# A change to a kernel

A Trainium2 kernel in raw Bass. Each change is traced through the code before it is run; then its result is given, and at the end why.

## The inputs

From the reference program:

~~~python
D_MODEL = 1024
BATCH = 1
SEQ = 512
DEPTH = 1
EPS = 1e-6
D_MIX = D_MODEL
HG_HEADS = 4
HG_DK = 128
HG_DV = 128
HG_WIDTH = HG_HEADS * HG_DV
HG_CHUNK = 64
NSA_HEADS = 8
NSA_KV_GROUPS = 2
NSA_HD = 64
NSA_WIDTH = NSA_HEADS * NSA_HD
NSA_KV = NSA_KV_GROUPS * NSA_HD
CMP_BLOCK = 32
CMP_STRIDE = 16
CMP_HIDDEN = 256
SEL_BLOCK = 64
N_SEL = 16
WINDOW = 512
Q_BLOCK = 128
ROPE_THETA = 10000.0
N_EXPERTS = 64
TOP_K = 8
N_GROUPS = 8
TOPK_GROUPS = 4
EXPERT_HIDDEN = 256
SHARED_HIDDEN = 256
ROUTED_SCALE = 2.5
EXPERT_BLOCK = 128
IN_SPLITS = (HG_WIDTH,) * 4 + (NSA_WIDTH,) + (NSA_KV,) * 6 + (3 * NSA_HEADS,)
IN_COLS = 4 * HG_WIDTH + NSA_WIDTH + 6 * NSA_KV + 3 * NSA_HEADS
DEPTH_2 = 2
HEAD_DIM = 64
N_Q_HEADS = 8
N_KV_HEADS = 2
ATTN_WIDTH = N_Q_HEADS * HEAD_DIM
KV_WIDTH = N_KV_HEADS * HEAD_DIM
LRU_HEADS = 4
LRU_WIDTH = LRU_HEADS * HEAD_DIM
CONV_GROUPS = 4
CONV_WIDTH = CONV_GROUPS * HEAD_DIM
MIX_WIDTH = ATTN_WIDTH + LRU_WIDTH + CONV_WIDTH
WINDOW_2 = 128
def setup_inputs(seed=0):
    out = dict(first_inputs(seed))
    for name, value in second_inputs(seed + 1).items():
        if name != "x":
            out[name + "_2"] = value
    return out
def setup_inputs(seed=0):
    import zlib
    import numpy as np
    out = dict(_drawn_inputs(seed))
    spreads = {}
    factors = {'norm1_g': 2.745,
     'hg_norm_g': 5.719,
     'cmp_pos_k': 8.0,
     'cmp_b1_k': 44.363,
     'cmp_b1_v': 43.662,
     'attn_sinks_2': 3.595,
     'lru_gate_a_b_2': 25.472,
     'lru_gate_x_b_2': 8.0,
     'g_final_2': 8.108,
     'cmp_pos_v': 6.705,
     'norm2_g': 3.924}
    for name, (base, spread) in spreads.items():
        noise = np.random.default_rng([zlib.crc32(name.encode()), seed]).standard_normal(out[name].shape)
        drawn = base * np.exp(spread * noise) if base else spread * noise
        out[name] = __import__('jax').numpy.asarray(drawn.astype(out[name].dtype))
    for name, factor in factors.items():
        out[name] = (out[name] * factor).astype(out[name].dtype)
    return out
~~~

## The kernel

This version passes the check below. Parts that the changes do not touch are left out, as marked.

~~~python
from contextlib import ExitStack, contextmanager
import numpy as np
import concourse.bass as bass
from concourse import mybir
F32 = mybir.dt.float32
F32R = mybir.dt.float32r
I32 = mybir.dt.int32
U32 = mybir.dt.uint32
BF16 = mybir.dt.bfloat16
ACT = mybir.ActivationFunctionType
ALU = mybir.AluOpType
AX = mybir.AxisListType
P = 128
S = 512
D = 1024
KD = D // P
TT = S // P
EPS = 1e-6
HEADS = 4
N_CMP, CMP_STRIDE, CMP_BLOCK = 31, 16, 32
E, TOPK, GROUPS, TOPG = 64, 8, 8, 4
# ... lines 22 to 25 left out
AHEAD = 6
FT = 22
NEG = -1e30
F0, Q0, KC, VC, KS, KW, VS, VW, NQ0, HI0, G0 = 0, 4, 8, 9, 10, 11, 12, 13, 14, 18, 22
IN_TILES = 26
IN_TILES_2 = 16
VEC_COLS = [
# ... lines 33 to 47 left out
VEC, NVEC = offsets(VEC_COLS)
CON, NCON = offsets(CONST_COLS)
class Chain:
    def __init__(self, eng, sem, base=0):
        self.eng, self.sem, self.base, self.n = eng, sem, base, 0
    def __call__(self, ins):
        self.n += 1
        ins.then_inc(self.sem, 1)
        self.eng.wait_ge(self.sem, self.base + self.n)
# ... lines 57 to 64 left out
    CHUNK = 1024
    def __init__(self, k, w, at, row, b, out, wk, slots=2, name=""):
        self.nc, self.w, self.at, self.row, self.b, self.out = k.nc, w, at, row, b, out
        self.slots, self.wk = slots, wk
        self.dots = k.sb(f"mod{name}_dots", [P, KD])
        self.loaded = [k.sem(f"mod{name}_loaded{s}") for s in range(slots)]
        self.summed, self.finished = k.sem(f"mod{name}_rows_summed"), k.sem(f"mod{name}_finished")
# ... lines 72 to 74 left out
    def load(self, dma, g, pieces):
        for i in pieces:
            dma.wait_ge(self.summed, KD * g + i + 1)
            dma.dma_start(self.wk[:, i % self.slots, :],
                          self.w[bass.ds(KD * g + (KD * self.at + i), 1)].rearrange("a p k -> (a p) k"))\
                .then_inc(self.loaded[i % self.slots], 16)
# ... lines 81 to 94 left out
LOG_EXP = "natural_log_exp_and_others"
# ... lines 96 to 99 left out
        self.loaded = [k.sem(f"loaded{s}") for s in range(2)]
        self.high_done, self.low_done, self.used = k.sems("high_done low_done used")
# ... lines 102 to 104 left out
    def load(self, sp, n, s, src):
        if not (isinstance(n, int) and self.base + n < 2):
            sp.wait_ge(self.low_done, n + self.base - 1)
        dst = self.raw[:, self.slot(s)]
        if len(src.shape) == 3:
            dst = dst.rearrange("p (a n) -> p a n", a=src.shape[1])
        sp.dma_start(dst, src).then_inc(self.loaded[self.slot(s)], 16)
    def split_high(self, act, r, s):
        n, q = 2 * r + s, self.slot(s)
        act.wait_ge(self.loaded[q], 16 * (r + (self.base + s) // 2 + 1))
        if not (isinstance(n, int) and self.base + n < 2):
            act.wait_ge(self.used, n + self.base - 1)
        self.nc.scalar.activation(self.high[:, q], self.raw[:, q], ACT.Copy).then_inc(self.high_done, 1)
    def split_low(self, dve, r, s):
        q = self.slot(s)
        dve.wait_ge(self.high_done, 2 * r + (s + self.base + 1))
        self.nc.vector.tensor_tensor(self.low[:, q], self.raw[:, q], self.high[:, q].bitcast(F32), ALU.subtract)\
            .then_inc(self.low_done, 1)
# ... lines 123 to 127 left out
    def ready(self, pe, r, s):
        pe.wait_ge(self.low_done, 2 * r + (s + self.base + 1))
    def part(self, s, c):
        return self.high[:, self.slot(s), c], self.low[:, self.slot(s), c]
class Root:
    def __init__(self, k, g, scale, sq, ps, made, name="root"):
        self.k, self.nc, self.g, self.scale, self.sq, self.ps, self.made = k, k.nc, g, scale, sq, ps, made
        self.squared, self.paired, self.summed, self.logged, self.rooted = (
            k.sem(f"{name}_{x}") for x in ("squared", "paired", "summed", "logged", "rooted"))
    def before(self, dve):
        if self.scale is None:
            self.nc.vector.tensor_copy(self.k.pre[:], self.g)
        else:
            self.nc.vector.scalar_tensor_tensor(out=self.k.pre[:], in0=self.scale, scalar=1.0, in1=self.g, op0=ALU.add, op1=ALU.mult)
    def square(self, act, n):
        if n == 0:
            self.nc.scalar.preload_act_table_set(LOG_EXP)
        act.wait_ge(self.made, n + 1)
        self.nc.scalar.activation(self.sq[n], self.k.xT[:, n, :], ACT.Square).then_inc(self.squared, 1)
# ... lines 147 to 156 left out
    def sum_each(self, pe):
        for n in range(KD):
            pe.wait_ge(self.squared, n + 1)
            mm = self.nc.tensor.matmul(self.ps, self.k.ones[:], self.sq[n], start=n == 0, stop=n == KD - 1)
        mm.then_inc(self.summed, 5)
    def root(self, act):
        act.wait_ge(self.summed, 5)
        self.nc.scalar.activation(self.k.rstd[:], self.ps, ACT.Ln, bias=self.k.eps[:, 0:1], scale=1.0 / D).then_inc(self.logged, 1)
        act.wait_ge(self.logged, 1)
        self.nc.scalar.activation(self.k.rstd[:], self.k.rstd[:], ACT.Exp, scale=-0.5).then_inc(self.rooted, 1)
def idle_products(k, pe, bank):
    k.nc.tensor.matmul(bank, k.ones[:], k.xT[:, 0, :], start=True, stop=True)
class Apply:
    def __init__(self, k, xn, parts, shift):
        self.k, self.nc, self.xn, self.parts, self.shift = k, k.nc, xn, parts, shift
        self.xn_ready, self.high_done, self.low_done = k.sems("xn_ready h_high h_low")
    def multiply_first(self, pe, banks, part, idle):
        idle_products(self.k, pe, idle)
        mm, (high, low) = self.nc.tensor.matmul, self.parts
# ... lines 176 to 187 left out
    def scalar(self, act):
        for n in range(KD):
            act.wait_ge(self.xn_ready, n + 1)
            self.nc.scalar.activation(self.parts[0][:, n, :], self.xn[n], ACT.Identity, bias=self.shift[:, n:n + 1])\
                .then_inc(self.high_done, 1)
# ... lines 193 to 218 left out
    def split_high(self, nc, act, r, s, j):
        act.wait_ge(self.up_in[s][j], 16 * (r + 1))
        nc.scalar.activation(self.high[:, j].rearrange("p k n -> p (k n)"), self.raw[:, s, j], ACT.Copy).then_inc(self.w_high, 1)
    def split_low(self, nc, dve, r, s, j):
        dve.wait_ge(self.w_high, 4 * r + 2 * s + j + 1)
        nc.vector.tensor_tensor(self.low[:, j].rearrange("p k n -> p (k n)"), self.raw[:, s, j],
                                self.high[:, j].rearrange("p k n -> p (k n)").bitcast(F32), ALU.subtract).then_inc(self.w_low, 1)
# ... lines 226 to 229 left out
class Tables:
# ... lines 231 to 234 left out
        self.block, self.is_here, self.of_block = k.sb("block", [P, TT, E]), k.sb("is_here", [P, TT, E], BF16), k.sb("of_block", [P, TT, 11, E], BF16)
# ... lines 236 to 239 left out
        self.ps = k.psum("table", 1)
        self.here, self.found, self.compared, self.done, self.ready = (
            k.sem(n) for n in ("here", "found", "compared", "table_done", "table_ready"))
# ... lines 243 to 279 left out
    def scale(self, n):
        return self.table[:, bass.ds(n, 1), 2:3].rearrange("p a q -> p (a q)")
class Kernel:
    def __init__(self, nc, t):
        self.nc, self.t = nc, t
        sb = nc.alloc_sbuf_tensor
        self.xT = sb("xT", [P, KD, S], F32)
        self.vec = sb("vec", [P, NVEC], F32)
        self.con = sb("con", [P, NCON], F32)
        self.ones = sb("ones", [P, P], F32)
        self.eps = sb("eps", [P, 1], F32)
        self.mod_first, self.mod_all = sb("mod", [P, 48], F32), sb("mod_all", [P, 144], F32)
        self.mod = self.mod_first
        self.pre = sb("pre", [P, KD], F32)
        self.decay = sb("decay", [P, 4], F32)
        self.lb, self.oml = sb("lb", [P, HEADS], F32), sb("oml", [P, HEADS], F32)
        self.rstd = sb("rstd", [P, S], F32)
        self.c_row = sb("c_row", [P, D], F32)
# ... lines 298 to 301 left out
    def stage(self, name):
        self.stages += 1
        self.tag = f"{name}{self.stages}_"
        with self.nc.cleanup_on_exit():
            yield
    def sem(self, name):
        return self.nc.alloc_semaphore(self.tag + name)
    def sems(self, names):
        return [self.sem(n) for n in names.split()]
    def sb(self, name, shape, dt=F32):
        return self.nc.alloc_sbuf_tensor(self.tag + name, shape, dt)
    def psum(self, name, banks):
        return self.nc.alloc_psum_tensor(self.tag + name + "_psum", [P, banks, S], F32)
    def v(self, name, a=0, b=None):
        lo, hi = VEC[name]
        return self.vec[:, lo + a:(hi if b is None else lo + b)]
# ... lines 318 to 419 stand in the diff
                self.nc.sbuf_tensor(f"h_low_{name}", [P, KD, S], F32R) as low:
            yield high, low
    def mm3(self, out, w, x, start, stop):
        mm = self.nc.tensor.matmul
        mm(out, w[0], x[0], start=start, stop=False)
        mm(out, w[0], x[1], start=False, stop=False)
        return mm(out, w[1], x[0], start=False, stop=stop)
    def feed_forward(self, layer, sub, then, beside=None, late=False):
        nc, m = self.nc, 24 * sub
        w_gu, w_dn = (self.t[f"ffn{1 + sub // 2}_{x}"][layer] for x in ("gu", "dn"))
        with nc.sbuf_tensor(f"sq_f{layer}{sub}", [P, KD, S], F32) as sq:
# ... lines 431 to 433 left out
    def second_mod(self, at, wk, slots=2, name=""):
        return Modulation(self, self.t["w_mod"], at, self.c_row[:], self.v("b_mod"), self.mod_all[:], wk, slots, name)
    def gated_layer(self, h, sq, shift, gate, w_gu, w_dn, then, beside=None, late=False):
        nc, xT, w = self.nc, self.xT, self.weights
        HALF = FT // 2
        ALL = FT + HALF
        next_g, next_scale, next_w = then
        with self.stage("ffn"):
            with nc.sbuf_tensor(self.tag + "scratch", [P, 2 * FT, S], F32) as scratch:
# ... lines 443 to 445 left out
            half = self.sb("half", [P, KD])
            ps = self.psum("ps", 8)
            norm = Apply(self, [scratch[:, n, :] for n in range(KD)], h, shift)
            rounds = 0
            if beside:
                at = CON["cos"][0]
                wk = self.con[:, at:at + 2 * Modulation.CHUNK].rearrange("p (s n) -> p s n", s=2)
                rounds, mod = beside[1], self.second_mod(beside[0], wk)
            gate_ps, silu_done, hid_done, hid_seen, hid_high_done, hid_low_done, half_done, out_done, added = self.sems(
                "gate_products silu_done hidden_done hidden_seen hidden_high_done hidden_low_done half_done out_done added")
            root = Root(self, next_g, next_scale, [sq[:, n, :] for n in range(KD)], ps[:, 0, :], added)
# ... lines 457 to 461 left out
            with nc.Block() as block:
# ... lines 463 to 570 left out
                    def split(r, s):
                        w.split_high(act, r, s)
# ... lines 573 to 598 left out
                def _(pool):
                    def hidden_high(r, s):
                        pool.wait_ge(hid_done, 2 * r + s + 3)
                        pool.sem_inc(hid_seen, 1)
                        nc.gpsimd.tensor_copy(hid_high[:, bass.ds(2 * r + s, 1), :].rearrange("p a t -> p (a t)"), sg[:, s, :])\
                            .then_inc(hid_high_done, 1)
                    in_pairs(pool, FT, hidden_high)
                @block.vector
                def _(dve):
                    dve.sem_inc(hid_done, 2)
                    def split(r, s):
                        w.split_low(dve, r, s)
                    def finish(r, s):
# ... lines 612 to 616 left out
                        part = lambda x: x[:, bass.ds(n, 1), :].rearrange("p a t -> p (a t)")
# ... lines 618 to 655 left out
                    for n in range(KD):
# ... lines 657 to 659 left out
                        nc.vector.scalar_tensor_tensor(out=xT[:, n, :], in0=ps[:, n, :], scalar=half[:, n:n + 1],
                                                       in1=xT[:, n, :], op0=ALU.mult, op1=ALU.add).then_inc(added, 1)
                    dve.sem_inc(w.used, 1)
                    if next_w:
                        w.split_both(dve, ALL + 1)
        w.base += ALL
    def first_mixer(self):
        nc, t, xT = self.nc, self.t, self.xT
        with ExitStack() as ctx:
# ... lines 669 to 678 stand in the diff
            kk, at = kk_at[:, 0:HEADS, :], kk_at[:, HEADS:, :]
            ctx.enter_context(self.stage("mix"))
            mod_rows = self.sb("mod_rows", [P, 2, Modulation.CHUNK])
            ptc, tmp = self.sb("ptc", [P, 2, TT, P]), self.sb("tmp", [P, S])
            wg, wgh, wgl = (self.sb(n, [P, KD, 24], dt) for n, dt in (("wg", F32), ("wg_high", F32R), ("wg_low", F32R)))
            w2, pos, hid = self.sb("w2", [P, 2, 2, 64]), self.sb("pos", [P, 2, 16]), self.sb("hid", [P, 2, 2, 2 * N_CMP])
# ... lines 685 to 690 stand in the diff
            items = [(qt, [(g, j) for g in range(2) for j in js], b) for qt in (3, 2, 1, 0)
# ... lines 692 to 696 left out
            flat = lambda x: x.rearrange("p n t -> p (n t)")
            q = proj[:, Q0:Q0 + HEADS, :]
# ... lines 699 to 733 left out
            (f_done, k_done, mm_done, grown, levels_out, roped, pc_zeroed, cmp_scored, cmp_masked, cmp_exp, cmp_scaled, cmp_turned,
             cmp_copied, hid_done) = self.sems(
                "f_done k_done mm_done grown levels_out roped pc_zeroed cmp_scored cmp_masked cmp_exp cmp_scaled cmp_turned cmp_copied "
                "hid_done")
            v_zeroed = self.sem("v_zeroed")
            (scores, masked, topped, expd, scaled, turned, copied, products, out_high, out_low, rooted, normed, hg_out, hg_high,
             hg_low, out_used, out_done, added) = self.sems(
                "scores masked topped expd scaled turned copied products out_high out_low rooted normed hg_out hg_high hg_low "
                "out_used out_done added")
            mod_a = Modulation(self, t["w_ada"], 2, first_row, self.v("b_ada"), self.mod_first[:], mod_rows[:], 2, "a")
            mod_b = self.second_mod(0, mod_rows[:], 2, "b")
            mod_c = self.second_mod(1, w.raw[:, (OUT + 2) % 2].rearrange("p (s n) -> p s n", s=2), 2, "c")
# ... lines 746 to 752 stand in the diff
                def _(sp):
                    def load(n):
                        if n in RAW:
                            src = t[f"w1_{RAW[n][0]}"][RAW[n][1]]
                        elif n < OUT:
                            src = t["w_in"][PIECE.index(n)]
# ... lines 759 to 770 stand in the diff
                    sp.wait_ge(evacuated, VC + 1)
                    for n in range(2):
                        for g in range(2):
                            rows = slice(64 * g, 64 * g + 64)
                            sp.dma_start(x[0:64, n, g, :], proj[rows, KC + n, 0:S - 16]).then_inc(x_loaded, 16)
                            sp.dma_start(x[64:128, n, g, :], proj[rows, KC + n, 16:S]).then_inc(x_loaded, 16)
                    for n in range(8, ALL - 2):
                        load(n)
                    sp.wait_ge(mod_c.summed, KD + mod_c.slots)
                    for n in range(ALL - 2, ALL):
# ... lines 781 to 786 stand in the diff
                    pool.wait_ge(x_loaded, 128)
                    nc.gpsimd.memset(flat(proj[:, KC:KC + 2, :]), 0.0).then_inc(pc_zeroed, 1)
                    for g in range(2, 4):
                        mod_a.load(pool, g, range(KD))
                    pool.wait_ge(mod_a.summed, 4 * KD + 2)
                    mod_b.load(pool, 0, range(KD))
                    pool.wait_ge(w.low_done, OUT + 1)
                    mod_c.load(pool, 0, range(KD))
                    pool.wait_ge(hg_out, HEADS)
                    mod_d.load(pool, 0, range(KD))
                @block.tensor
                def _(pe):
                    mm, turn_tile = nc.tensor.matmul, nc.tensor.transpose
                    ident = self.c("ident")
                    def free(name):
# ... lines 802 to 818 stand in the diff
                            m.then_inc(tile_done, 1)
                    def gate_tile():
                        pe.wait_ge(wg_low, 1)
                        pe.wait_ge(evacuated, GATES - 2)
# ... lines 823 to 825 left out
                        m.then_inc(tile_done, 1)
                    def level(i):
                        if i == 0:
                            pe.wait_ge(k_done, 1)
                            pe.wait_ge(evacuated, Q0 + 4)
# ... lines 831 to 886 left out
                    def compressed_scores():
                        pe.wait_ge(misc_free, misc["k_cmp"] + 1)
                        pe.wait_ge(evacuated, place(NQ0 + 3) + 1)
                        for qt in range(TT):
                            for g in range(2):
                                rows = slice(64 * g, 64 * g + 64)
                                for j in range(4):
                                    c = qt * P + j * 32
                                    m = mm(ps[:, 3 + g, c:c + N_CMP], proj[rows, NQ0 + j, qt * P:(qt + 1) * P], k_cmp[rows, :],
                                           start=True, stop=True)
                        m.then_inc(cmp_scored, 1)
                    def compressed_turn():
                        pe.wait_ge(cmp_scaled, 1)
                        pe.wait_ge(misc_free, misc["hid_v"] + 1)
                        for g in range(2):
                            for qt in range(TT):
# ... lines 903 to 910 stand in the diff
                    level(1)
# ... lines 912 to 1077 left out
                def _(act):
                    a = nc.scalar.activation
                    def split(n, tiles=0, outs=0):
                        act.wait_ge(w.loaded[n % 2], 16 * (n // 2 + 1))
                        if tiles:
                            act.wait_ge(tile_done, tiles)
                        if outs:
                            act.wait_ge(out_used, outs)
                        a(w.high[:, n % 2], w.raw[:, n % 2], ACT.Copy).then_inc(w.high_done, 1)
# ... lines 1087 to 1093 stand in the diff
                    def blocks_out(i):
                        m = 1 << (i - 1)
                        act.wait_ge(mm_done, i + 1)
                        for lo in range(0, P, 2 * m):
                            ins = a(at_chunks[lo:lo + m, :, lo + m:lo + 2 * m],
                                    ps[lo:lo + m, 3:7, :].rearrange("p b (c t) -> p (b c) t", t=P)[:, :, lo + m:lo + 2 * m], ACT.Copy)
                        ins.then_inc(levels_out, 1)
                    def gelu(n, name):
                        act.wait_ge(misc_done, misc[name] + 1)
                        for half, b in ((0, MISC), (1, 6)):
                            ins = a(hid[:, n, half, :], ps[:, b, 0:2 * N_CMP], ACT.Gelu_apprx_tanh,
                                    bias=self.v("b1_k" if n == 0 else "b1_v")[:, half:half + 1])
                        ins.then_inc(misc_free, 1)
                        act.wait_ge(misc_free, misc[name] + 1)
                        act.sem_inc(hid_done, 1)
# ... lines 1109 to 1124 stand in the diff
                    evacuate(6, scale=P ** -0.5)
                    evacuate(7, scale=P ** -0.5)
# ... lines 1127 to 1234 left out
                def _(dve):
                    v = nc.vector
                    chain = Chain(dve, chain_s)
                    def split(n):
                        if n - 1 in RAW:
                            dve.wait_ge(w.low_done, n)
                        dve.wait_ge(w.high_done, splits.index(n) + 1)
                        v.tensor_tensor(w.low[:, n % 2], w.raw[:, n % 2], w.high[:, n % 2].bitcast(F32), ALU.subtract)\
                            .then_inc(w.low_done, 1)
# ... lines 1244 to 1275 left out
                    def compressed_top():
# ... lines 1277 to 1285 left out
                        v.tensor_tensor(seen, seen, wide(ctop[:]), ALU.subtract).then_inc(cmp_masked, 1)
                    def compressed_scale():
                        dve.wait_ge(cmp_exp, 1)
                        chain(v.tensor_reduce(cden[:], seen, AX.X, ALU.add))
                        chain(v.reciprocal(cfac[:], cden[:]))
                        dve.wait_ge(misc_free, misc["turn_g"] + 1)
                        chain(v.tensor_tensor(cfac[:], cfac[:], gates[:, :, 0:8], ALU.mult))
# ... lines 1293 to 1300 stand in the diff
                    mod_b.free(dve)
                    mod_c.free(dve)
                    mod_d.free(dve)
# ... lines 1304 to 1310 stand in the diff
                    dve.wait_ge(f_done, HEADS)
                    v.tensor_scalar(flat(kk[:]), flat(f), -1.0, 1.0, ALU.mult, ALU.add).then_inc(k_done, 1)
# ... lines 1313 to 1321 left out
                    v.tensor_tensor(flat(q), flat(q), flat(f), ALU.mult).then_inc(grown, 1)
# ... lines 1323 to 1365 left out
                    dve.wait_ge(row_ready, 1)
# ... lines 1367 to 1372 left out
                    rope(NQ0 + 3, "rope_q3")
                    split(16)
# ... lines 1375 to 1380 stand in the diff
                        s = by_head(scores_of(i), i)
                        part = s[:, :, qt * P:(qt + 1) * P]
                        mask = self.c("causal").unsqueeze(1).broadcast_to([P, len(heads), P])
                        v.tensor_tensor(part, part, mask, ALU.add).then_inc(masked, 1)
                        dve.wait_ge(masked, i + 1)
                        v.tensor_reduce(top[:, 4 * i:4 * i + len(heads)], s, AX.X, ALU.max, negate=True).then_inc(topped, 1)
                    def scale(i):
# ... lines 1388 to 1395 left out
                    def out_to_low(qt):
                        dve.wait_ge(out_high, 4 - qt)
                        part = lambda z: z[:, 4:8, qt * P:(qt + 1) * P]
# ... lines 1399 to 1453 left out
    def second_mixer(self, layer, then):
        nc, t, xT, w = self.nc, self.t, self.xT, self.weights
        SLABS, OUTS = IN_TILES_2 // 2, KD // 2
        ALL = SLABS + OUTS
        next_g, next_scale, next_w = then
        STEPS, FIRST = 2 * TT, IN_TILES_2 - 2 * TT
# ... lines 1460 to 1510 left out
                    def first_piece():
                        w.ready(pe, 0, 0)
                        for mm in norm.multiply_first(pe, (ps[:, 0, :], ps[:, 1, :]),
                                                      lambda k, u: w.part(0, slice(k * 2 * P + u * P, k * 2 * P + (u + 1) * P)), ps[:, 2, :]):
                            mm.then_inc(tile_done, 1)
# ... lines 1516 to 1630 left out
                    def split(n):
                        if 2 <= n < SLABS + 2:
                            act.wait_ge(tile_done, 2 * n - 2)
                            act.sem_inc(w.used, 1)
                        w.split_high(act, 0, n)
# ... lines 1636 to 1718 left out
                    def split(n):
                        w.split_low(dve, 0, n)
# ... lines 1721 to 1833 left out
        nc, xT = self.nc, self.xT
# ... lines 1835 to 1839 left out
                def _(dve):
                    for n in range(KD):
                        nc.vector.scalar_tensor_tensor(out=out[:, n, :], in0=xT[:, n, :], scalar=self.pre[:, n:n + 1], in1=self.rstd[:],
                                                       op0=ALU.mult, op1=ALU.mult).then_inc(normed, 1)
                @block.sync
                def _(sp):
                    for n in range(KD):
                        sp.wait_ge(normed, n + 1)
                        sp.dma_start(self.t["out"][n * P:(n + 1) * P, :], out[:, n, :]).then_inc(stored, 16)
                    sp.wait_ge(stored, 16 * KD)
# ... lines 1850 to 1864 left out
        nc, xT, t = self.nc, self.xT, self.t
        M = TT * E
        shift = self.mod[:, 24:32]
# ... lines 1868 to 2064 left out
    def experts(self, hid, hT, wg, even, then, xg, gathered, late_expert, block_expert, used_pairs, weights, tables):
        nc, xT, t, w = self.nc, self.xT, self.t, self.weights
        gate, g = self.mod[:, 40:48], self.v("final_g")
        next_g, next_scale, next_w = then
        R, R_ALWAYS = NBLK // 2, E // 2
        FIRST = R_ALWAYS - AHEAD // 2
        H = KD // 2
        with self.stage("experts"):
            raw = weights.raw
            high, low = weights.high, weights.low
            with nc.sbuf_tensor(self.tag + "acc", [P, TT, D], F32) as acc:
# ... lines 2076 to 2091 left out
            gain, eps2 = self.sb("gain", [P, KD]), self.sb("eps2", [P, 1])
# ... lines 2093 to 2368 left out
                    def split(r, s, j):
                        n = 2 * r + s
                        if isinstance(n, int) and n == 0:
                            return
                        act.wait_ge(gu_done, 2 * n + j - 1)
                        weights.split_high(nc, act, r, s, j)
# ... lines 2375 to 2407 left out
                    def root(i, src, at):
                        act.wait_ge(totals, i + 1)
                        r = self.rstd[:, at]
                        a(r, src, ACT.Ln, bias=eps2[:, 0:1], scale=1.0 / D).then_inc(logged, 1)
                        act.wait_ge(logged, i + 1)
                        a(r, r, ACT.Exp, scale=-0.5)
# ... lines 2414 to 2456 left out
                    def split(r, s, j):
                        weights.split_low(nc, dve, r, s, j)
# ... lines 2459 to 2599 left out
    hq, hf, hi, hgt, nq, kc, vc, ks, vs, kw, vw, ng = (w[:, at[n]:at[n + 1]] for n in range(12))
    fm = np.concatenate([hf, hq, kc, vc, ks, kw, vs, vw, nq[:, PAIRED], hi, hgt], axis=1)
    by_row = lambda w: np.ascontiguousarray(w.T).reshape(-1, P, D)
    a = {"xT": np.ascontiguousarray(i["x"][0].T), "w_ada": by_row(i["w_ada"][0]), "w_in": pair_groups(fm),
         "c_row": np.ascontiguousarray(np.broadcast_to(i["c"], (P, D))), "c_row_2": np.ascontiguousarray(np.broadcast_to(i["c_2"], (P, D))),
         "w_gates": np.ascontiguousarray(ng.reshape(KD, P, 8, 3).transpose(1, 0, 3, 2).reshape(P, KD, 24))}
# ... lines 2606 to 2635 left out
    vecs = {
        "b_ada": i["b_ada"][0], "norm1_g": i["norm1_g"][0], "lb0": i["hg_lb_logits"][0],
        "lb1": i["hg_lb_logits"][1], "hg_norm_g": i["hg_norm_g"][0], "b1_k": i["cmp_b1_k"][0], "b1_v": i["cmp_b1_v"][0],
        "norm2_g": i["norm2_g"][0], "final_g": i["final_g"], "b_mod": i["b_mod_2"], "g_norm": i["g_norm_2"], "conv_w": i["lru_conv_w_2"], "conv_b": i["lru_conv_b_2"],
        "gate_a_b": i["lru_gate_a_b_2"], "gate_x_b": i["lru_gate_x_b_2"], "lam": i["lru_lambda_2"],
        "sc_conv_w": i["sc_conv_w_2"], "g_final": i["g_final_2"],
# ... lines 2642 to 2658 left out
        k.weights = Weights(k)
# ... lines 2660 to 2686 left out
~~~

## The check

Each version is built for the chip and then run in the instruction-level simulator with its race detector on. The run must end, and the outputs must be finite and agree with the reference within bounds. A version can fail by a data race, a semaphore race, a deadlock, NaN or inf, wrong values, a read of memory that it has not written, or a refusal by the build. The simulator fills memory that was never written with NaN and refuses most reads of bytes that still belong to an earlier tile. The race detector takes semaphore waits and drains, with what follows from them, as order. Queue order serves between TensorE's matmuls and transposes, except in the row-tile case below; on another engine it does not order a compute instruction's write after an earlier compute instruction's read, whatever the distance. It also counts as data races, when nothing orders them, two engines on one PSUM bank and 32-partition quadrant, reads included; two matmuls from different row tiles of one tiling mode into one bank and quadrant; and two Pool instructions in which different Q7 cores both read or both write the same 16 partitions, the cores being counted from each operand's start partition. A wait on an engine's compute instruction covers its earlier compute instructions. Most reads of SBUF or PSUM bytes last written under another tensor's name are refused, padding included.

## Change 1, to the kernel above

~~~diff
--- before.py
+++ after.py
@@ -318,102 +318,6 @@
     def c(self, name):
         lo, hi = CON[name]
         return self.con[:, lo:hi]
-    def start(self, next_w, first_row, second_row, row_ready):
-        nc, t, w = self.nc, self.t, self.weights
-        SLOTS, CH = 4, Modulation.CHUNK
-        with self.stage("start"):
-            wk, dots = self.sb("wk", [P, SLOTS, 2, CH]), self.sb("dots", [P, 2 * KD])
-            sq, ps = self.sb("sq", [P, KD, S]), self.psum("ps", 2)
-            e, s2, z, pos = (self.sb(x, [P, 4]) for x in "e s2 z pos".split())
-            loaded, halves = [self.sem(f"loaded{s}") for s in range(SLOTS)], [self.sem(f"half{n}") for n in range(2 * SLOTS)]
-            (vec_loaded, row_loaded, x_loaded, ones_done, there, c_ready, abs_done, lb_sub, lb_done, chain_s, summed) = self.sems(
-                "vec_loaded row_loaded x_loaded ones_done there c_ready abs_done lb_sub lb_done chain summed")
-            root = Root(self, self.v("norm1_g"), self.mod[:, 8:16], [sq[:, n, :] for n in range(KD)], ps[:, 1, :], there)
-            with nc.Block() as block:
-                @block.sync
-                def _(sp):
-                    sp.dma_start(first_row, t["c_row"]).then_inc(row_loaded, 16)
-                    sp.dma_start(self.vec[:], t["vecs"]).then_inc(vec_loaded, 16)
-                    for k in range(SLOTS):
-                        sp.dma_start(wk[:, k], t["w_ada"][k:KD + k + 1:KD].rearrange("a p n -> p a n")).then_inc(loaded[k], 16)
-                    w.load(sp, 0, 0, next_w[0])
-                    sp.dma_start(self.xT[:], t["xT"].rearrange("(n p) t -> p n t", p=P)).then_inc(x_loaded, 16)
-                    for g in range(2):
-                        for k in range(SLOTS, KD):
-                            if g == 0:
-                                sp.wait_ge(summed, 2 * (k - SLOTS) + 2)
-                            sp.dma_start(wk[:, k - SLOTS, g, :], t["w_ada"][KD * g + k]).then_inc(halves[SLOTS * g + k - SLOTS], 16)
-                    w.load(sp, 1, 1, next_w[1])
-                    sp.dma_start(self.c_row[:], t["c_row_2"]).then_inc(second_row, 16)
-                @block.gpsimd
-                def _(pool):
-                    nc.gpsimd.memset(self.eps[:], EPS).then_inc(ones_done, 1)
-                    nc.gpsimd.memset(self.ones[:], 1.0).then_inc(ones_done, 1)
-                @block.scalar
-                def _(act):
-                    act.wait_ge(row_loaded, 16)
-                    nc.scalar.activation(first_row, first_row, ACT.Silu).then_inc(c_ready, 1)
-                    act.wait_ge(vec_loaded, 16)
-                    nc.scalar.activation(e[:], self.v("lam"), ACT.Abs).then_inc(abs_done, 1)
-                    act.wait_ge(abs_done, 1)
-                    nc.scalar.activation(e[:], e[:], ACT.Exp, scale=-1.0).then_inc(abs_done, 1)
-                    act.wait_ge(lb_sub, 1)
-                    nc.scalar.activation(self.lb[:], self.lb[:], ACT.Sigmoid).then_inc(lb_done, 1)
-                    w.split_high(act, 0, 0)
-                    act.wait_ge(x_loaded, 16)
-                    act.sem_inc(there, KD)
-                    for n in range(KD):
-                        root.square(act, n)
-                    act.wait_ge(ones_done, 2)
-                    root.root(act)
-                    act.wait_ge(second_row, 16)
-                    nc.scalar.activation(self.c_row[:], self.c_row[:], ACT.Silu).then_inc(row_ready, 1)
-                @block.vector
-                def _(dve):
-                    chain, v, poly = Chain(dve, chain_s), nc.vector, self.decay
-                    dve.wait_ge(vec_loaded, 16)
-                    v.tensor_tensor(self.lb[:], self.v("lb0"), self.v("lb1"), ALU.subtract).then_inc(lb_sub, 1)
-                    dve.wait_ge(abs_done, 2)
-                    chain(v.tensor_scalar(z[:], e[:], 2.0, None, ALU.add))
-                    chain(v.reciprocal(z[:], z[:]))
-                    chain(v.tensor_tensor(z[:], z[:], e[:], ALU.mult))
-                    chain(v.tensor_tensor(s2[:], z[:], z[:], ALU.mult))
-                    chain(v.tensor_scalar(poly[:], s2[:], 2.0 / 17, 2.0 / 15, ALU.mult, ALU.add))
-                    for n in (13, 11, 9, 7, 5, 3, 1):
-                        chain(v.tensor_tensor(poly[:], poly[:], s2[:], ALU.mult))
-                        chain(v.tensor_scalar(poly[:], poly[:], 2.0 / n, None, ALU.add))
-                    chain(v.tensor_tensor(poly[:], poly[:], z[:], ALU.mult))
-                    chain(v.tensor_scalar(pos[:], self.v("lam"), -1.0, 0.0, ALU.mult, ALU.max))
-                    chain(v.tensor_tensor(poly[:], poly[:], pos[:], ALU.add))
-                    v.tensor_scalar(poly[:], poly[:], -8.0, None, ALU.mult)
-                    dve.wait_ge(lb_done, 1)
-                    v.tensor_scalar(self.oml[:], self.lb[:], -1.0, 1.0, ALU.mult, ALU.add)
-                    dve.wait_ge(c_ready, 1)
-                    def rows(k, g):
-                        x = wk[:, k % SLOTS, g, :]
-                        n = KD * g + k
-                        v.scalar_tensor_tensor(out=x, in0=x, scalar=1.0, in1=first_row, op0=ALU.mult, op1=ALU.mult,
-                                               accum_out=dots[:, n:n + 1]).then_inc(summed, 1)
-                    for k in range(SLOTS):
-                        dve.wait_ge(loaded[k], 16)
-                        for g in range(2):
-                            rows(k, g)
-                    w.split_low(dve, 0, 0)
-                    for g in range(2):
-                        for k in range(SLOTS, KD):
-                            dve.wait_ge(halves[SLOTS * g + k - SLOTS], 16)
-                            rows(k, g)
-                    dve.wait_ge(summed, 2 * KD)
-                    chain(v.tensor_tensor(self.mod[:, 0:16], dots[:], self.v("b_ada", 0, 16), ALU.add))
-                    root.before(dve)
-                @block.tensor
-                def _(pe):
-                    pe.wait_ge(ones_done, 2)
-                    pe.wait_ge(vec_loaded, 16)
-                    pe.wait_ge(loaded[SLOTS - 1], 16)
-                    for _ in range(4):
-                        nc.tensor.matmul(ps[:, 0, 0:NVEC], self.ones[:], self.vec[:], start=True, stop=True)
-                    root.sum_each(pe)
     @contextmanager
     def parts(self, name):
         with self.nc.sbuf_tensor(f"h_high_{name}", [P, KD, S], F32R) as high, \
@@ -669,10 +573,10 @@
             ctx.enter_context(self.stage("pieces"))
             w = self.weights = Weights(self)
             first_row = self.sb("first_row", [P, D])[:]
-            second_row, row_ready = self.sems("second_row row_ready")
-            self.start([t["w_in"][n].rearrange("p k n -> p (k n)") for n in range(2)], first_row, second_row, row_ready)
             tile = lambda name, shape, dt=F32: ctx.enter_context(nc.sbuf_tensor(name, shape, dt))
             with nc.sbuf_tensor("first_high", [P, KD, S], F32R) as hh, nc.sbuf_tensor("first_low", [P, KD, S], F32R) as hl:
+                pass
+            with nc.sbuf_tensor("first_xs", [P, KD, S], F32), nc.sbuf_tensor("first_squares", [P, KD, S], F32) as sq:
                 pass
             h = ctx.enter_context(self.parts("1"))
             proj, kk_at = tile("proj", [P, IN_TILES, S]), tile("kk_at", [P, 2 * HEADS, S])
@@ -685,6 +589,8 @@
             gates, k_cmp, v_cmp = self.sb("gates", [P, TT, 24]), self.sb("k_cmp", [P, N_CMP]), self.sb("v_cmp", [P, 4, P])
             ctop, cden, cfac = (self.sb(n, [P, TT, 8]) for n in ("ctop", "cden", "cfac"))
             dec = self.sb("dec", [P, HEADS * TT])
+            dots, gain = self.sb("dots", [P, 2 * KD]), self.sb("gain", [P, KD])
+            lam_e, lam_s, lam_z, lam_pos = (self.sb(x, [P, 4]) for x in "lam_e lam_s lam_z lam_pos".split())
             ps = self.psum("ps", 8)
             MISC = 7
             bank = lambda b: ps[:, b, :]
@@ -746,7 +652,17 @@
             mod_d = self.second_mod(2, kk_at[:].rearrange("p (s a) n -> p s (a n)", a=2), 4, "d")
             FIRST_BESIDE = 6
             RECURRENT = (11, 13, 15, 16)
-            norm = Apply(self, [proj[:, n, :] for n in range(IN_TILES - KD, IN_TILES)], h, self.mod[:, 0:8])
+            FIRST = 4
+            ROWS = 7
+            row_slots = [flat(proj[:, FIRST + 2 * j:FIRST + 2 * j + 2, :]) for j in range(ROWS)]
+            first_w = kk_at[:].rearrange("p (a m) t -> p a (m t)", a=2).rearrange("p a (k n) -> p a k n", k=KD)
+            hn = [proj[:, n, :] for n in range(IN_TILES - KD, IN_TILES)]
+            first_bank = lambda at_: bank(at_ if at_ < FIRST else at_ % 3)
+            row_in, x_in, first_w_in = ([self.sem(f"{name}{j}") for j in range(n)] for name, n in (("row_in", ROWS), ("x_in", 2), ("first_w_in", 2)))
+            (vec_loaded, c_loaded, ones_done, c_ready, lam_done, lb_sub, lb_done, row_summed, squared, square_sums, first_logged, first_rooted,
+             xn_made, h_made, h_high, h_low, second_row, row_ready) = self.sems(
+                "vec_loaded c_loaded ones_done c_ready lam_done lb_sub lb_done row_summed squared square_sums first_logged first_rooted "
+                "xn_made h_made h_high h_low second_row row_ready")
             root = Root(self, self.v("norm2_g"), self.mod[:, 32:40], [proj[:, n, :] for n in range(NQ0, NQ0 + 8)], bank(out_bank[0]), added)
             with nc.Block() as block:
                 @block.sync
@@ -759,12 +675,37 @@
                         else:
                             src = t["w_out"][n - OUT]
                         w.load(sp, n, n, src.rearrange("p k n -> p (k n)"))
+                    def ada(i):
+                        k, shift = i // 2, i % 2
+                        if i >= ROWS:
+                            sp.wait_ge(row_summed, i - ROWS + 1)
+                        sp.dma_start(row_slots[i % ROWS], t["w_ada"][k if shift else KD + k]).then_inc(row_in[i % ROWS], 16)
+                    def first_weights(half):
+                        ks = slice(4 * half, 4 * half + 4)
+                        for a in range(2):
+                            sp.dma_start(first_w[:, a, ks, :], t["w_in"][a][:, ks, :]).then_inc(first_w_in[half], 16)
+                    sp.dma_start(first_row, t["c_row"]).then_inc(c_loaded, 16)
+                    sp.dma_start(self.vec[:], t["vecs"]).then_inc(vec_loaded, 16)
+                    for i in range(2):
+                        ada(i)
+                    for half in range(2):
+                        sp.dma_start(xT[:, 4 * half:4 * half + 4, :],
+                                     t["xT"][4 * P * half:4 * P * (half + 1)].rearrange("(n p) t -> p n t", p=P)).then_inc(x_in[half], 16)
+                    first_weights(0)
+                    for i in range(2, 12):
+                        ada(i)
+                    first_weights(1)
+                    for i in range(12, 2 * KD):
+                        ada(i)
+                    for n in range(2):
+                        sp.sem_inc(w.loaded[n], 16)
+                    load(2)
                     sp.dma_start(wg[:], t["w_gates"]).then_inc(small_loaded, 16)
                     for n, name in enumerate("kv"):
                         sp.dma_start(w2[:, n], t[f"w2_{name}"]).then_inc(small_loaded, 16)
                         sp.dma_start(pos[:, n], t[f"pos_{name}"]).then_inc(small_loaded, 16)
-                    for n in range(2, 4):
-                        load(n)
+                    load(3)
+                    sp.dma_start(self.c_row[:], t["c_row_2"]).then_inc(second_row, 16)
                     sp.dma_start(self.con[:], t["consts"]).then_inc(con_loaded, 16)
                     for n in range(4, 8):
                         load(n)
@@ -781,6 +722,8 @@
                         load(n)
                 @block.gpsimd
                 def _(pool):
+                    nc.gpsimd.memset(self.eps[:], EPS).then_inc(ones_done, 1)
+                    nc.gpsimd.memset(self.ones[:], 1.0).then_inc(ones_done, 1)
                     for g in range(2):
                         mod_a.load(pool, g, range(KD))
                     nc.gpsimd.memset(v_cmp[:], 0.0).then_inc(v_zeroed, 1)
@@ -802,17 +745,31 @@
                         if misc[name]:
                             pe.wait_ge(misc_free, misc[name])
                         return bank(MISC)
-                    def first_piece():
-                        w.ready(pe, 0, 0)
-                        for m in norm.multiply_first(pe, (bank(0), bank(1)),
-                                                     lambda k, u: w.part(0, slice(k * 2 * P + u * P, k * 2 * P + (u + 1) * P)), bank(2)):
-                            m.then_inc(tile_done, 1)
+                    def first_tiles():
+                        pe.wait_ge(ones_done, 2)
+                        pe.wait_ge(vec_loaded, 16)
+                        for _ in range(4):
+                            mm(bank(6)[:, 0:NVEC], self.ones[:], self.vec[:], start=True, stop=True)
+                        for n in range(KD):
+                            pe.wait_ge(squared, n + 1)
+                            m = mm(bank(MISC), self.ones[:], sq[:, n, :], start=n == 0, stop=n == KD - 1)
+                        m.then_inc(square_sums, 1)
+                        idle_products(self, pe, bank(6))
+                        for k in range(KD):
+                            if k % 4 == 0:
+                                pe.wait_ge(first_w_in[k // 4], 32)
+                            pe.wait_ge(h_made, k + 1)
+                            for i in range(FIRST):
+                                m = mm(bank(i), first_w[:, i // 2, k, (i % 2) * P:(i % 2 + 1) * P], hn[k], start=k == 0, stop=k == KD - 1)
+                                if k == KD - 1:
+                                    m.then_inc(tile_done, 1)
                     def project(i, ks=range(KD)):
                         n, u, at_ = PIECE[i // 2], i % 2, place(i)
                         w.ready(pe, 0, n)
-                        if at_ >= 3:
-                            pe.wait_ge(evacuated, at_ - 2)
+                        pe.wait_ge(evacuated, at_ - 2)
                         for k in ks:
+                            if i == FIRST:
+                                pe.wait_ge(h_low, k + 1)
                             c = slice(k * 2 * P + u * P, k * 2 * P + (u + 1) * P)
                             m = self.mm3(bank(at_ % 3), w.part(n, c), (h[0][:, k, :], h[1][:, k, :]), start=k == 0, stop=k == KD - 1)
                         if KD - 1 in ks:
@@ -903,8 +860,8 @@
                                 m = turn_tile(ps[:, 5 + g, qt * P:(qt + 1) * P], pc[:, qt, 4 * g:4 * g + 4, :].rearrange("p h k -> p (h k)"),
                                               ident)
                         m.then_inc(cmp_turned, 1)
-                    first_piece()
-                    for i in range(2, 9):
+                    first_tiles()
+                    for i in range(FIRST, 9):
                         project(i)
                     level(0)
                     project(9)
@@ -1087,7 +1044,7 @@
                     def evacuate(i, func=ACT.Copy, scale=1.0):
                         at_ = place(i)
                         act.wait_ge(tile_done, at_ + 1)
-                        a(proj[:, i, :], bank(at_ % 3), func, scale=scale).then_inc(evacuated, 1)
+                        a(proj[:, i, :], first_bank(at_), func, scale=scale).then_inc(evacuated, 1)
                     def turned_tile(tile, name):
                         act.wait_ge(misc_done, misc[name] + 1)
                         a(proj[:, tile, :], bank(MISC), ACT.Copy).then_inc(misc_free, 1)
@@ -1109,16 +1066,43 @@
                     def copy_misc(out, name, cols):
                         act.wait_ge(misc_done, misc[name] + 1)
                         a(out, bank(MISC)[:, 0:cols], ACT.Copy).then_inc(misc_free, 1)
-                    norm.scalar(act)
-                    w.split_high(act, 0, 1)
+                    act.sem_inc(w.high_done, 2)
+                    act.wait_ge(c_loaded, 16)
+                    a(first_row, first_row, ACT.Silu).then_inc(c_ready, 1)
+                    act.wait_ge(vec_loaded, 16)
+                    a(lam_e[:], self.v("lam"), ACT.Abs).then_inc(lam_done, 1)
+                    act.wait_ge(lam_done, 1)
+                    a(lam_e[:], lam_e[:], ACT.Exp, scale=-1.0).then_inc(lam_done, 1)
+                    act.wait_ge(lb_sub, 1)
+                    a(self.lb[:], self.lb[:], ACT.Sigmoid).then_inc(lb_done, 1)
+                    nc.scalar.preload_act_table_set(LOG_EXP)
+                    for n in range(KD):
+                        if n % 4 == 0:
+                            act.wait_ge(x_in[n // 4], 16)
+                        a(sq[:, n, :], xT[:, n, :], ACT.Square).then_inc(squared, 1)
+                    act.wait_ge(square_sums, 1)
+                    act.wait_ge(ones_done, 1)
+                    a(self.rstd[:], bank(MISC), ACT.Ln, bias=self.eps[:, 0:1], scale=1.0 / D).then_inc(first_logged, 1)
+                    act.wait_ge(first_logged, 1)
+                    a(self.rstd[:], self.rstd[:], ACT.Exp, scale=-0.5).then_inc(first_rooted, 1)
+                    for n in range(KD):
+                        act.wait_ge(xn_made, n + 1)
+                        a(hn[n], hn[n], ACT.Identity, bias=self.mod[:, n:n + 1]).then_inc(h_made, 1)
+                        if n:
+                            act.wait_ge(h_made, n)
+                            a(h[0][:, n - 1, :], hn[n - 1], ACT.Copy).then_inc(h_high, 1)
+                    act.wait_ge(h_made, KD)
+                    a(h[0][:, KD - 1, :], hn[KD - 1], ACT.Copy).then_inc(h_high, 1)
+                    split(2)
                     act.wait_ge(small_loaded, 80)
                     a(wgh[:], wg[:], ACT.Copy).then_inc(wg_high, 1)
                     evacuate(0, ACT.Sigmoid)
                     evacuate(1, ACT.Sigmoid)
-                    split(2, 2)
                     evacuate(2, ACT.Sigmoid)
                     evacuate(3, ACT.Sigmoid)
-                    split(3, 4)
+                    split(3)
+                    act.wait_ge(second_row, 16)
+                    a(self.c_row[:], self.c_row[:], ACT.Silu).then_inc(row_ready, 1)
                     evacuate(4, scale=P ** -0.5)
                     evacuate(5, scale=P ** -0.5)
                     split(4, 6)
@@ -1293,8 +1277,38 @@
                         keep = self.c("cmp_keep").unsqueeze(1).broadcast_to([P, 8, N_CMP])
                         chain(v.tensor_tensor(seen[:, 0], seen[:, 0], keep, ALU.mult))
                         v.tensor_tensor(seen, seen, wide(cfac[:]), ALU.mult).then_inc(cmp_scaled, 1)
-                    norm.vector(dve)
-                    w.split_low(dve, 0, 1)
+                    def modulate(k):
+                        dve.wait_ge(row_summed, 2 * k + 2)
+                        v.scalar_tensor_tensor(out=self.pre[:, k:k + 1], in0=dots[:, 2 * k:2 * k + 1], scalar=self.v("norm1_g", k, k + 1),
+                                               in1=gain[:, k:k + 1], op0=ALU.mult, op1=ALU.add)
+                        chain(v.tensor_tensor(self.mod[:, k:k + 1], dots[:, 2 * k + 1:2 * k + 2], self.v("b_ada", k, k + 1), ALU.add))
+                        if k == 0:
+                            dve.wait_ge(first_rooted, 1)
+                        v.scalar_tensor_tensor(out=hn[k], in0=xT[:, k, :], scalar=self.pre[:, k:k + 1], in1=self.rstd[:],
+                                               op0=ALU.mult, op1=ALU.mult).then_inc(xn_made, 1)
+                    def low_h(n):
+                        dve.wait_ge(h_high, n + 1)
+                        v.tensor_tensor(h[1][:, n, :], hn[n], h[0][:, n, :].bitcast(F32), ALU.subtract).then_inc(h_low, 1)
+                    dve.sem_inc(w.low_done, 2)
+                    dve.wait_ge(vec_loaded, 16)
+                    v.tensor_tensor(self.lb[:], self.v("lb0"), self.v("lb1"), ALU.subtract).then_inc(lb_sub, 1)
+                    chain(v.scalar_tensor_tensor(out=gain[:], in0=self.v("b_ada", KD, 2 * KD), scalar=1.0, in1=self.v("norm1_g"),
+                                                 op0=ALU.add, op1=ALU.mult))
+                    dve.wait_ge(c_ready, 1)
+                    for i in range(2 * KD):
+                        dve.wait_ge(row_in[i % ROWS], 16 * (i // ROWS + 1))
+                        x_row = row_slots[i % ROWS]
+                        v.scalar_tensor_tensor(out=x_row, in0=x_row, scalar=1.0, in1=first_row, op0=ALU.mult, op1=ALU.mult,
+                                               accum_out=dots[:, i:i + 1]).then_inc(row_summed, 1)
+                        if i % 2:
+                            modulate(i // 2)
+                    dve.wait_ge(lb_done, 1)
+                    chain(v.tensor_scalar(self.oml[:], self.lb[:], -1.0, 1.0, ALU.mult, ALU.add))
+                    for n in range(3):
+                        low_h(n)
+                    split(2)
+                    for n in range(3, KD):
+                        low_h(n)
                     dve.wait_ge(wg_high, 1)
                     v.tensor_tensor(wgl[:], wg[:], wgh[:].bitcast(F32), ALU.subtract).then_inc(wg_low, 1)
                     mod_a.free(dve)
@@ -1304,7 +1318,6 @@
                     forget(0)
                     forget(1)
                     mod_a.multiply(dve, 0, range(0, 2))
-                    split(2)
                     forget(2)
                     mod_a.multiply(dve, 0, range(2, 3))
                     forget(3)
@@ -1375,6 +1388,19 @@
                     mod_b.multiply(dve, 0, range(5, 7))
                     split(17)
                     mod_b.multiply(dve, 0, range(7, 8))
+                    dve.wait_ge(lam_done, 2)
+                    chain(v.tensor_scalar(lam_z[:], lam_e[:], 2.0, None, ALU.add))
+                    chain(v.reciprocal(lam_z[:], lam_z[:]))
+                    chain(v.tensor_tensor(lam_z[:], lam_z[:], lam_e[:], ALU.mult))
+                    chain(v.tensor_tensor(lam_s[:], lam_z[:], lam_z[:], ALU.mult))
+                    chain(v.tensor_scalar(self.decay[:], lam_s[:], 2.0 / 17, 2.0 / 15, ALU.mult, ALU.add))
+                    for n in (13, 11, 9, 7, 5, 3, 1):
+                        chain(v.tensor_tensor(self.decay[:], self.decay[:], lam_s[:], ALU.mult))
+                        chain(v.tensor_scalar(self.decay[:], self.decay[:], 2.0 / n, None, ALU.add))
+                    chain(v.tensor_tensor(self.decay[:], self.decay[:], lam_z[:], ALU.mult))
+                    chain(v.tensor_scalar(lam_pos[:], self.v("lam"), -1.0, 0.0, ALU.mult, ALU.max))
+                    chain(v.tensor_tensor(self.decay[:], self.decay[:], lam_pos[:], ALU.add))
+                    v.tensor_scalar(self.decay[:], self.decay[:], -8.0, None, ALU.mult)
                     def find_top(i):
                         qt, heads, _ = items[i]
                         dve.wait_ge(scores, i + 1)
~~~

### Trace

1. Hunks in order.
- `start` removed: its block, wk, ps and about 28 semaphores go, along with the end-of-block barrier.
- Allocation: `first_xs` and `first_squares` (sq) are opened and closed before `h`.
- Small tensors added: `dots`, `gain`, four `lam_*`.
- `norm` replaced by `row_slots` (proj 4..17), `first_w` (view of kk_at), `hn` (proj 18..25), `first_bank`, 11 indexed and 18 named semaphores.
- sync: loads for c_row, vecs, 16 w_ada rows, xT and two weight pieces, with `sem_inc(w.loaded[n], 16)`.
- gpsimd: eps and ones memsets.
- tensor: `first_tiles`, four tiles in banks 0-3; `project` from 4; an `h_low` wait.
- scalar: silu, lambda, lb, squares, root, h, splits, and a moved c_row silu.
- vector: `modulate`, `low_h`, the row loop, moved split(2), decay late.

2. Does `sq` alias live data? Two closed pairs of 16 KiB tensors precede `parts("1")`, so by size sq lies on h_low_1. ACT writes sq under that name and PE reads it under the same name. h[1] is first written by `low_h(0)` after `h_high`. ACT reached that after `act.wait_ge(square_sums, 1)`, whose increment follows the eighth sum. Reads precede overwrites, and h[1] is read only after its own writes.

3. Row ring: ROWS is 7, slots are proj 4+2j and 5+2j, last 16,17; each flattened slot is 1024 floats, like `first_row`. ada(0) to ada(6) need no wait. ada(7) waits `row_summed` 1, which is row 0 finished in slot 0. ada(15) waits 9, row 8, slot 1. DVE waits 16*(i//7+1): i=0 gives 16, i=7 gives 32, i=15 gives 48 on slot 1. Each reload is issued only after the earlier count was consumed, so two DMAs are never in flight on one of these semaphores.

4. Values: even i loads `w_ada[KD + k]` (scale), odd i loads `w_ada[k]` (shift). `gain` is (b_scale+1)*g, and pre is dot*g + gain, equal to (1+dot+b)*g. mod[k] is the shift dot plus b_ada[k]. The columns match the old order of `dots + b_ada` followed by `before`.

5. Same-engine hazards in `modulate(k)`: `dve.wait_ge(row_summed, 2k+2)` covers both dots. The pre write is unchained, but the following `chain(...)` wait on the mod write covers it as an earlier instruction. rstd is guarded by `first_rooted` at k=0. gain was chained. xT is read after first_rooted, which follows the ACT waits on both x_in semaphores. Nothing remains open there.

6. h: ACT waits `xn_made` n+1, which also covers mod column n. It biases hn[n] in place and then waits `h_made` n before copying hn[n-1]. The last copy waits 8. `low_h(n)` waits `h_high` n+1. PE waits `h_made` k+1 before reading hn[k]. All three only read hn afterwards.

7. When are proj 4..25 overwritten? `evacuate(4)` waits tile_done 5, which needs project(4). That waits for low_done 3, from split(2) behind every row instruction on DVE, and for `h_low` 1 to 8. So slots and hn are all finished.

8. first_w: kk_at [P,8,512] becomes [P,2,8,256]; `w_in[a][:, ks, :]` is [P,4,256], which matches. Each half gets two DMAs of 16 and PE waits 32, the full sum. kk is overwritten after `f_done`, downstream of the evacuations and thus of tile_done 4. Printed `at` writers wait `mm_done`, later still. Both matmul operands are F32.

9. PSUM: groups 0 to 3 are open together but in separate banks, so first_mm clears do not cross (the Trainium skill's PSUM page gives the zero region as one bank by written quadrants). Bank 7 holds the square sums, which ACT reads. PE's next write there follows its `h_made` waits, which follow Ln. In `first_tiles`, bank 6 receives only throwaway products from PE. Tile 3 in bank 3 is evacuated before level(0), which waits `evacuated` 8. project(4) uses bank 1 with evacuated 2, project(5) bank 2 with 3, project(6) bank 0 with 4. Each covers the old tile.

10. Weight counts: loaded[0] gets 16 by `sem_inc`, then load(2) adds 16; `split(2)` waits 32, reachable only with both. The DMA page's rule says a DMA semaphore should be 0 at first DMA use. Could the early 16 break it? The increment is issued first on the same SP queue, no wait can be met by a mixture of partial counts, and the full total is still demanded. A builder check on this is not printed, so some doubt stays. high_done is 2 then 3, and DVE waits splits.index(2)+1, which is 3 if the unseen list starts 0,1,2 as the old order implies. low_done starts at 2: load(2) needs 1, load(3) needs 2, load(4) needs 3 after split(2).

11. High and low slots 0 and 1 have no earlier reader now, so dropping the tile waits of split(2) and split(3) is sound.

12. Cycle hunt. ACT waits lb_sub, which DVE issues right after vec_loaded. DVE at i=1 waits first_rooted, needing x_in (both DMAs sit ahead of any SP wait) and PE, which needs ones, vec and the squares. SP at ada(7) needs one row. DVE `split(2)` needs all eight h_high, which need xn_made 8, already issued. ACT split(2) needs load(2), after ada(15). PE project(4) needs evacuations 0 and 1, which follow small_loaded 80 (five DMAs). second_row is issued after load(3), whose wait is already met. No cycle.

13. Lost barrier: vec readers on ACT, DVE and PE each wait vec_loaded. eps: ACT waits ones_done 1, and PE's sums already needed 2. lb and oml: DVE waits lb_done and chains oml before `forget`. The c_row silu is guarded by DVE's existing `row_ready` wait; the multiply lines around it are left out, but mod_b rows load only after mod_a's end. decay is chained and used in a later stage; lam_e is guarded by lam_done 2.

14. Space: additions are about 160 bytes per partition, the large scratch is gone, and the total cannot be formed. Semaphores grow by about two dozen, with no printed sign of nearing the limit.

15. Weighing: no printed fault was found. The riskiest access is DVE and DMA scratch in proj 4..17 against `evacuate(4)`, closed by `w.ready(pe, 0, n)` behind split(2). Remaining doubt is the pre-incremented `w.loaded` and names in unseen lines. The forecast is a pass.

Verdict before the run: it passes the check (chance of passing: 80 in 100).

### Result

The version passed the check. It also gave the right result on a Trainium2 chip.

## Why change 1 passed

A near version failed with a data race:

~~~text
RaceCondition: Single-core race (core 0)
READ(oml) without proper synchronization with prior op WRITE(oml) which is DVE instruction #43, but this READ is only synchronized with DVE instructions through #42.
Prior Instruction I-2610 : DVE TensorScalarPtr wait:S[mix2_lb_done]>=1 out=[dt.float32@oml_set:[[4, 128], [1, 4]]] in=[dt.float32@lb_set:[[4, 128], [1, 4]], -1, 1] op0=AluOpType.mult reverse0=False op1=AluOpType.add reverse1=False apply_transpose=False is_tensor_scalar_addr=False is_scalar_tensor_tensor=False is_tensor_tensor_scan=False negate_second_output=False 
[cut]
~~~

From that version to this one:

~~~diff
--- before.py
+++ after.py
@@ -1304,5 +1304,5 @@
                             modulate(i // 2)
                     dve.wait_ge(lb_done, 1)
-                    v.tensor_scalar(self.oml[:], self.lb[:], -1.0, 1.0, ALU.mult, ALU.add)
+                    chain(v.tensor_scalar(self.oml[:], self.lb[:], -1.0, 1.0, ALU.mult, ALU.add))
                     for n in range(3):
                         low_h(n)
~~~

The easiest place to break was the move of the `oml` write out of `start`. There it stood unchained, but later in the same DVE stream `dve.wait_ge(summed, 2 * KD)` covered it, and the block of `start` ended before any mixer instruction.

Now the write sits in the mixer's own DVE stream, after all the row instructions. Behind it come `low_h` and `split(2)`, which wait on ACT counts and increment `h_low` and `w.low_done` without waiting on DVE's own completion.

This version keeps it right with `chain(v.tensor_scalar(self.oml[:], self.lb[:], ...))`: the increment is on the write, and DVE waits for it before going on. The near version differs only in that wrapper. Its message names I-2610, the write of `oml` behind `mix2_lb_done`, as DVE instruction #43, with the reader synchronized only through #42. The reader is cut; it is likely in `forget`, whose body is left out.

The rule is in the message and in the Trainium skill's VectorE page: program order does not make a same-engine read after write safe; a semaphore wait does.

The other reuses close as well. The row slots and `hn` are read out before `evacuate(4)`, because `project(4)` needs `low_done` 3 and all eight `h_low`.

The trace in hindsight. The forecast was right. Step 13 decided it: "DVE waits lb_done and chains oml before `forget`" is exactly the line whose absence fails in the near version, though the step gave it half a sentence and step 15 ranked the `proj` scratch as riskier. Steps 3, 7 and 12 close the ring, its reuse and the cycle. Step 10 left open whether `sem_inc(w.loaded[n], 16)` before the first DMA, and the unseen order of `splits`, would be accepted; the pass settles both for this program, on the simulator and on the chip. Steps 7, 10 and 13 rested partly on left-out lines: `place`, `splits`, and the lines around the `row_ready` wait. Step 14's space total could not be formed; the build settles it.

To carry over. When a setup block is merged into the block that consumes its results, check for each small VectorE result that a semaphore wait covering its write stands before its first reader, since the old block's end or a later wait may have been its only cover.
